# A change to a kernel

A Trainium2 kernel in raw Bass. Each change is traced through the code before it is run; then its result is given, and at the end why.

## The inputs

From the reference program:

~~~python
D_MODEL = 1024
BATCH = 1
SEQ = 1024
DEPTH = 1
D_MIX = D_MODEL
D_SGU = D_MIX // 2
SGU_GROUPS = 4
SGU_GROUP_DIM = D_SGU // SGU_GROUPS
CHUNK = 128
N_HEADS = 8
HEAD_DIM = (D_MIX - D_SGU) // N_HEADS
N_KV_HEADS = 2
GQA_GROUP = N_HEADS // N_KV_HEADS
ROT_DIM = HEAD_DIM // 4
ROPE_THETA = 500000.0
IDX_HEADS = 8
IDX_DIM = 64
TOPK_MAX = 256
Q_BLOCK = 128
D_FF = 4 * D_MODEL
EPS = 1e-6
COL_SIZES = (D_SGU, D_SGU,
             N_HEADS * HEAD_DIM,
             N_KV_HEADS * HEAD_DIM,
             N_KV_HEADS * HEAD_DIM,
             IDX_HEADS * IDX_DIM,
             IDX_DIM,
             IDX_HEADS)
D_IN = sum(COL_SIZES)
_first_inputs = first_inputs
_narrow_inputs = first_inputs
RWKV_WIDTH = D_MODEL // 2
RWKV_HEAD = 64
RWKV_HEADS = RWKV_WIDTH // RWKV_HEAD
DECAY_LORA = 64
AAA_LORA = 64
GATE_LORA = 128
LNX_EPS = 64e-5
DECAY_SCALE = math.exp(-0.5)
SSM_WIDTH = D_MODEL // 2
SSM_GROUP = 16
SSM_GROUPS = SSM_WIDTH // SSM_GROUP
SSM_STATE = 64
def setup_inputs(seed=0):
    out = dict(first_inputs(seed))
    for name, value in second_inputs(seed + 1).items():
        if name != "x":
            out[name + "_2"] = value
    return out
def setup_inputs(seed=0):
    import zlib
    import numpy as np
    out = dict(_drawn_inputs(seed))
    spreads = {}
    factors = {}
    for name, (base, spread) in spreads.items():
        noise = np.random.default_rng([zlib.crc32(name.encode()), seed]).standard_normal(out[name].shape)
        drawn = base * np.exp(spread * noise) if base else spread * noise
        out[name] = __import__('jax').numpy.asarray(drawn.astype(out[name].dtype))
    for name, factor in factors.items():
        out[name] = (out[name] * factor).astype(out[name].dtype)
    return out
~~~

## The kernel

This version passes the check below. Parts that the changes do not touch are left out, as marked.

~~~python
from contextlib import ExitStack, nullcontext
import numpy as np
import concourse.bass as bass
from concourse import mybir
P = 128
S = 1024
D = 1024
HALF = 512
KT = D // P
NT = S // P
D_SGU = 512
HEADS = 8
# ... lines 13 to 20 left out
GATE_TILES = 16
SSM_TILES = 16
RING = 4
# ... lines 24 to 61 left out
        self.sem = nc.alloc_semaphore(name) if ctx is None else ctx.enter_context(nc.semaphore(name))
# ... lines 63 to 67 left out
        self.sem, self.of, self.base, self.every = of.sem, of, base, every
# ... lines 69 to 72 left out
        self.nc, self.ctx, self.dram = nc, ctx, dram
        self.names, self.shared, self.passing = {}, {}, None
        self.ring_order, self.ring_turn = [], 0
        self.psum = ctx.enter_context(nc.psum_tensor("psum", [P, 8, HALF], F32))
        self.ring = self.sbuf(ctx, "weight_ring", [P, RING, KT * P])
# ... lines 78 to 82 left out
        self.slab_loaded = [self.flag(f"slab_loaded_{i}") for i in range(RING)]
        self.slab_used = self.flag("slab_used")
        self.slab_high = self.flag("slab_high")
        self.slab_split = self.flag("slab_split")
        self.tile_high = self.flag("tile_high")
        self.tile_split = self.flag("tile_split")
        self.part_free = self.flag("part_free")
        self.acc_free = self.flag("acc_free")
        self.posted = self.flag("posted")
# ... lines 92 to 104 left out
    def sbuf(self, ctx, name, shape, dt=F32):
        n = self.names[name] = self.names.get(name, 0) + 1
        return ctx.enter_context(self.nc.sbuf_tensor(name if n == 1 else f"{name}_{n}", shape, dt))
# ... lines 108 to 110 left out
    def twin(self, ctx, name, shape):
        with ExitStack() as passing:
            operand = self.sbuf(passing, name + "_operand", shape, F32R)
        return self.sbuf(ctx, name, shape), operand
# ... lines 115 to 125 left out
    def stay_busy(self, pe, bank, times):
        for _ in range(times):
            pe.matmul(self.psum[:, bank, 0:P], self.const("ident"), self.const("ident"), start=True, stop=True)
# ... lines 129 to 132 left out
    def col(self, name, t=0, n=1):
        at = COL_AT[name][0] + t
        return self.cols[:, at:at + n]
    def const(self, name):
        at, n = CONST_AT[name]
# ... lines 138 to 151 left out
    sem, value = chain
# ... lines 153 to 164 left out
    weights, cols = after
# ... lines 166 to 169 left out
def rms_norm(nc, K, ctx, src, tiles, out, gain, bias=None, add=None, size=None, eps="eps",
             side=None, store=None):
    size = size or tiles * P
    with ExitStack() as ctx:
# ... lines 174 to 178 left out
        sq0, used0, root0, scale0, scaled0 = (K.sq_ready.n, K.sq_used.n, K.root_ready.n,
# ... lines 180 to 277 left out
def opening(nc, K, x, of, cos, sin, room, w_val):
# ... lines 279 to 281 left out
    with ExitStack() as ctx:
# ... lines 283 to 294 left out
        used0, loaded0, load0 = K.slab_used.n + RING, [f.n for f in K.slab_loaded], K.load_done.n
        sq0, sq_used0, root0, dve0, act0, pe0 = (f.n for f in (K.sq_ready, K.sq_used, K.root_ready, K.dve_done,
                                                               K.act_done, K.pe_done))
        _, after = K.turn_of_ring()
        by_pe = [s for s in range(FIRST_BY_PE, LATER) if (s - FIRST_BY_PE) % 2 == 0 or s > FIRST_BY_PE + 2 * (ALTERNATE - 1)]
        by_dve = [s for s in range(LATER) if s not in by_pe]
        at = {}
# ... lines 302 to 308 left out
        with nc.Block(no_gpsimd_drain=True) as block:
            @block.sync
            def _(sp):
# ... lines 312 to 322 left out
                weights, cols = after
# ... lines 324 to 419 left out
            def _(act):
# ... lines 421 to 434 left out
                act.activation(root, psum[:, 4:6, :].rearrange("p b f -> p (b f)"), ACT.Ln, scale=1.0 / D,
                               bias=K.col("eps")).then_inc(K.root_ready.sem, 1)
# ... lines 437 to 460 left out
ROT_ORDER = (9, 5, 6, 7, 8, 0, 1, 2, 3, 4)
# ... lines 462 to 473 left out
def rotate_and_score(nc, K, x, parts, rot, cos, sin, packed, partner, score, val, w_idx, w_val, bits):
    N = 10
    weights = [K.dram["w_rot"][t] for t in ROT_ORDER]
    high, low = parts
    psum = K.psum
    used0, loaded0 = K.slab_used.n + RING, [f.n for f in K.slab_loaded]
    ahead, after = K.turn_of_ring()
# ... lines 481 to 485 left out
    with ExitStack() as ctx:
        w_high = K.sbuf(ctx, "weight_high", [P, 2, KT * P], F32R)
        w_low = K.sbuf(ctx, "weight_low", [P, 2, KT * P], F32R)
# ... lines 489 to 514 left out
        with nc.Block(no_gpsimd_drain=True) as block:
# ... lines 516 to 656 left out
            def _(dve):
                def split_w(t):
                    dve.wait_ge(K.slab_high.sem, high0 + t + 1)
                    dve.tensor_tensor(out=w_low[:, t % 2, :], in0=K.ring[:, t % RING, :],
                                      in1=w_high[:, t % 2, :].bitcast(F32), op=ALU.subtract).then_inc(K.slab_split.sem, 1)
# ... lines 662 to 690 left out
                def add_mod(q):
                    n, k = divmod(q, KT)
                    if q < FIRST_BY_RING:
                        slab = slots[q % 4]
                        dve.wait_ge(landed[q % 4].sem, landed0[q % 4] + 16 * (q // 4 + 1))
                    else:
                        m = q - FIRST_BY_RING
                        slab = K.ring[:, 2 + m % 2, :]
# ... lines 699 to 759 left out
def select_and_gate(nc, K, parts, merged, score, bits, rot, found, cos, sin, packed):
    high, low = parts
# ... lines 762 to 769 left out
    ahead, after = K.turn_of_ring()
    assert ahead
    with ExitStack() as ctx:
# ... lines 773 to 777 left out
        w_high = K.sbuf(ctx, "weight_high", [P, 2, KT * P], F32R)
        w_low = K.sbuf(ctx, "weight_low", [P, 2, KT * P], F32R)
# ... lines 780 to 788 left out
        bias = K.sbuf(ctx, "b_spatial", [P, 4, P])
# ... lines 790 to 797 left out
        used0, loaded0, load0 = K.slab_used.n, [f.n for f in K.slab_loaded], K.load_done.n
# ... lines 799 to 808 left out
        with nc.Block(no_gpsimd_drain=True) as block:
# ... lines 810 to 832 left out
            def _(pe):
# ... lines 834 to 857 left out
                def gate(t):
# ... lines 859 to 1168 left out
def attend(nc, K, rot, val, never, found, out, gated):
    LOGITS, TURNED, VALUES = 4, 2, 0
    COPIES, SUMS = 4, 4
# ... lines 1172 to 1182 left out
    def due(at, first, every):
        a, rest = divmod(at - first, every)
# ... lines 1185 to 1187 left out
    with ExitStack() as ctx:
# ... lines 1189 to 1193 left out
        low = K.sbuf(ctx, "minus_max", [P, 2, HEADS])
# ... lines 1195 to 1245 left out
        with nc.Block(no_gpsimd_drain=True) as block:
# ... lines 1247 to 1361 left out
            def _(act):
                def exponentials(i):
# ... lines 1364 to 1368 left out
                    act.activation(logit[:, i % COPIES, 0:n], logit[:, i % COPIES, 0:n], ACT.Exp, scale=-1.0,
                                   bias=low[:, a % 2, u:u + 1], accum_out=total[:, a % SUMS, u:u + 1]) \
# ... lines 1371 to 1406 left out
            def _(dve):
# ... lines 1408 to 1483 left out
                    for a in due(i, STORE, HEADS):
                        store(a)
                K.dve_done.n = c.n
        for f, n in ((gated_squared, 1), (gated_summed, 1), (gated_rooted, 2), (gated_normed, 4), (K.pool_done, 2)):
            f.n += n
def mix_and_ffn(nc, K, x_twin, room_twin, hid_twin, weights, x_from, w_up, w_down, gain, bias, first, x_dram, kept, out=None, shared_block=None):
    OUTS, MIX, PAIRS, STEPS = 4, 2 * KT, FT // 2, 56
    SLOTS, REC = 6, 7 * HALF
    x_kept, p1_kept_dram, hid_dram, s2_dram = kept
    ahead, after = K.turn_of_ring()
    assert ahead
    halves = (slice(0, HALF), slice(HALF, S))
    (x, x_operand), (room, room_operand), (hid_b, hid_operand) = x_twin, room_twin, hid_twin
    psum = K.psum
    ones = K.const("ones")
    used0, loaded0 = K.slab_used.n + RING, [f.n for f in K.slab_loaded]
    def plain(at):
        return at.bitcast(F32)
    def tiles(buf, i, n=1):
        return buf[:, i * HALF:(i + n) * HALF]
# ... lines 1504 to 1538 left out
    with ExitStack() as ctx:
# ... lines 1540 to 1544 left out
        source = [(pair_high, pair_low), (late_operand[:, 0:KT * HALF], late_operand[:, KT * HALF:2 * KT * HALF])]
# ... lines 1546 to 1556 left out
        def term(buf, plain_buf, i):
            low = slice((8 * i + 4) * HALF, (8 * i + 8) * HALF)
            return buf[:, 8 * i * HALF:(8 * i + 4) * HALF], buf[:, low], plain_buf[:, low]
# ... lines 1560 to 1576 left out
        (w_rounded, w_split, pair_rounded, pair_split) = K.slab_high, K.slab_split, K.tile_high, K.tile_split
# ... lines 1578 to 1610 left out
        def mix_bank(i):
            return psum[:, 1 + i % 3, :]
# ... lines 1613 to 1623 left out
        def wait_used(eng, n):
            if n < MIX:
                eng.wait_ge(K.slab_used.sem, used0 + n + 1)
            elif n == MIX:
                wait_product(eng, "p1", 0)
            else:
                wait_product(eng, "p2", n - MIX - 1)
# ... lines 1631 to 1643 left out
                return j - 4 - KT
            deep = 2 if first and j < begin[Y_0A] else 4
            return j - deep if j >= deep else None
        def wait_record(eng, i):
            if i >= 2:
                wait(eng, record_stored[i % 2], 32 * (i // 2))
        def w_high(n):
            return parts_operand[:, (n % 2) * KT * P:(n % 2 + 1) * KT * P]
        def w_low(n):
            return parts_operand[:, (2 + n % 2) * KT * P:(3 + n % 2) * KT * P]
        def down_weights(n):
            at = 2 * HALF if steps[n][0] == "p65" else 0
            return w_raw[n % 3][:, at:at + 2 * HALF]
        def residual(h, t):
            return x[:, t, halves[h]]
        NORMED, AHEAD = OPERANDS + 5 + STEPS, SLABS + 2 * PAIRS + STEPS
        def next_high(h, t):
            return x_operand[:, t, halves[h]]
        def next_low(h, t):
            return hid_operand[:, 2 * t + h, :]
        def next_w(n):
# ... lines 1665 to 1667 left out
        with nc.Block(no_gpsimd_drain=True) if shared_block is None else nullcontext(shared_block) as block:
            @block.sync
            def _(sp):
                def load(n):
                    slot = n % RING
                    wait(sp, w_split, n - RING + 1)
                    if n < MIX:
                        sp.dma_start(K.ring[:, slot, :], weights[n % KT]).then_inc(K.slab_loaded[slot].sem, 16)
# ... lines 1676 to 1707 left out
                def load_w(n):
# ... lines 1709 to 1721 left out
                    if what in ("p1", "p2", "p4"):
                        at = {"p1": 0, "p2": 8, "p4": 24}[what]
                        sp.dma_start(to[:, 0:2 * HALF], w_down[at + u]).then_inc(sem, 16)
                    elif what == "p65":
                        at = slice((u % 2) * HALF, (u % 2 + 1) * HALF)
                        sp.dma_start(tiles(to, 1), w_down[24 + u // 2][:, at]).then_inc(sem, 16)
                        sp.dma_start(tiles(to, 2), w_down[16 + u // 2][:, at]).then_inc(sem, 16)
                        sp.dma_start(tiles(to, 0), w_down[u // 2][:, at]).then_inc(sem, 16)
                    elif what == "p7":
                        sp.dma_start(to[:, 0:2 * HALF], w_down[u]).then_inc(sem, 16)
                        sp.dma_start(to[:, 2 * HALF:4 * HALF], w_down[16 + u]).then_inc(sem, 16)
                    else:
# ... lines 1734 to 1738 left out
                        sp.dma_start(to[:, 2 * HALF:4 * HALF], w_down[8 + u]).then_inc(sem, 16)
                def load_h(n):
# ... lines 1741 to 1746 left out
                    elif n == 1:
# ... lines 1748 to 1753 left out
                    if what == "p65":
                        sp.dma_start(to, hid_dram[u][:, slot * HALF:(slot + 2) * HALF]).then_inc(h_loaded[n % 4].sem, 16)
                    else:
# ... lines 1757 to 1762 stand in the diff
                for n in range(RING + 1, MIX + RING + 1):
                    load(n)
                    if n == MIX + 2:
                        keep_x(0)
                for m in range(PAIRS + 1):
                    if MIX + RING + 1 + m <= MIX + PAIRS:
                        load(MIX + RING + 1 + m)
# ... lines 1770 to 1798 left out
                for n in range(STEPS):
# ... lines 1800 to 1805 left out
                    if 50 <= n < 50 + RING and after is not None:
                        slab, cols = n - 50, after[1]
                        sp.dma_start(K.ring[:, slab, 0:cols], after[0][slab]).then_inc(K.slab_loaded[slab].sem, 16)
                    if n == 54 and not first:
                        for t in range(OUTS):
                            wait(sp, scaled, t + 1)
                            sp.dma_start(out[:, t, halves[1]], tiles(written[1], t)).then_inc(K.store_done.sem, 16)
                if first:
                    sp.wait_ge(added.sem, added0 + 3 * KT)
                    sp.dma_start(x_dram[:, :, halves[1]], x[:, :, halves[1]]).then_inc(later_x_stored.sem, 16)
                    for t in range(KT):
                        sp.wait_ge(added.sem, added0 + 3 * KT + t + 1)
                        sp.dma_start(x_dram[:, t, halves[0]], x[:, t, halves[0]]).then_inc(stored.sem, 16)
# ... lines 1819 to 1821 left out
                else:
                    for t in range(OUTS, KT):
                        wait(sp, scaled, t + 1)
                        sp.dma_start(out[:, t, halves[1]], tiles(written[1], t)).then_inc(K.store_done.sem, 16)
                    for t in range(KT):
                        wait(sp, scaled, KT + t + 1)
                        sp.dma_start(out[:, t, halves[0]], tiles(written[0], t)).then_inc(K.store_done.sem, 16)
                    wait(sp, K.store_done, 32 * KT)
            @block.tensor
            def _(pe):
                def sum_of(bank, of, begins=True, ends=True):
                    return pe.matmul(psum[:, bank, :], ones, of, start=begins, stop=ends)
                def mix(half, t, inside=None):
# ... lines 1835 to 1837 left out
                        wait(pe, mix_squared if first else added, i - 2)
                    for k in range(KT):
                        if t == 0:
                            wait(pe, pair_split, half * KT + k + 1)
                        at = slice(k * P, (k + 1) * P)
                        high, low = source[half]
                        for m, (w, h) in enumerate(((w_high(i), high), (w_high(i), low), (w_low(i), high))):
                            mm = pe.matmul(mix_bank(i), w[:, at], tiles(h, k), start=(k == 0 and m == 0),
                                           stop=(k == KT - 1 and m == 2))
                        if k == KT // 2 and inside:
                            inside()
                    mm.then_inc(K.slab_used.sem, 1)
                def mix_first_two():
                    high, low = source[0]
                    def term(i, k, w, h, start=False, stop=False):
                        return pe.matmul(mix_bank(i), w[:, k * P:(k + 1) * P], tiles(h, k), start=start, stop=stop)
                    def terms_of_high(i, ks, w, opens=False):
                        for k in ks:
                            if i == 0 and opens:
                                wait(pe, pair_rounded, k + 1)
                            term(i, k, w, high, start=opens and k == 0)
                    def terms_of_low(i, ks):
                        for k in ks:
                            if i == 0:
                                wait(pe, pair_split, k + 1)
                            mm = term(i, k, w_high(i), low, stop=k == KT - 1)
                        return mm
                    wait(pe, w_rounded, 1)
                    terms_of_high(0, range(3), w_high(0), True)
                    wait(pe, w_split, 1)
                    terms_of_high(0, range(3), w_low(0))
                    for k in range(3, KT):
                        terms_of_high(0, (k,), w_high(0), True)
                        terms_of_high(0, (k,), w_low(0))
                    terms_of_low(0, range(4))
                    wait(pe, w_rounded, 2)
                    terms_of_high(1, range(KT), w_high(1), True)
                    wait(pe, w_split, 2)
                    terms_of_high(1, range(6), w_low(1))
# ... lines 1877 to 1879 left out
                def sum_given(half):
                    wait(pe, mix_added, KT * (half + 1))
                    sum_of(6 + half, given[:, halves[half]]).then_inc(summed.sem, 1)
# ... lines 1883 to 1889 left out
                def sum_squares(bank, group, begins=True, idle=0):
                    many = SQUARES[group][1]
                    for i in range(many):
                        j = begin[group] + i
                        K.stay_busy(pe, 4, idle)
                        wait(pe, sq_made, j + 1)
                        sum_of(bank, sq_at(j), begins=begins and i == 0, ends=i == many - 1).then_inc(sq_summed.sem, 1)
                def pass_over(bank, w_parts, at, of, i, opens, closes, resumed):
                    (high, low), (h, l) = w_parts, of
                    for m, (w, r) in enumerate(((high, h), (high, l), (low, h))):
                        mm = pe.matmul(bank, w[:, at:at + P], tiles(r, i), start=opens and m == 0,
                                       stop=closes and m == 2, skip_group_check=resumed)
                    return mm
                def early(what, m):
                    w_at, k0, slab = (HALF, 0, m) if what == "p1" else (0, KT // 2, m + 1)
                    w = w_high(slab), w_low(slab)
                    for k in range(OUTS):
                        if what == "p1" and m == 0:
                            pe.wait_ge(pair_split.sem, split0 + k + 1)
                        if what == "p2" and m == 0:
                            pe.wait_ge(pair_split.sem, split0 + OUTS + k + 1)
# ... lines 1911 to 1921 left out
                def down(what, n, u):
# ... lines 1923 to 1932 left out
                    base, opens = {"p1": (0, u == 0), "p2": (OUTS, u == 0), "p7": (0, False), "p4": (0, False),
                                   "p3": (OUTS, False)}[what]
                    for t in range(OUTS):
# ... lines 1936 to 1940 left out
                            wait(pe, c_added, OUTS + t + 1)
                        for kk in range(2):
# ... lines 1943 to 1949 stand in the diff
                        mix(1, 0, lambda: sum_given(0))
                    elif first and i in (12, 13):
# ... lines 1952 to 1954 left out
                for m in range(PAIRS + 1):
                    wait(pe, w_split, MIX + m + 1)
# ... lines 1957 to 2012 left out
            def _(act):
# ... lines 2014 to 2021 left out
                def log_of(to, bank):
                    logs.append(to)
                    act.activation(to, psum[:, bank, :], ACT.Ln, scale=1.0 / D, bias=K.col("eps")).then_inc(log_made.sem, 1)
# ... lines 2025 to 2029 left out
                    root_of(which[0])
                def round_normed(h, t, count):
                    wait(act, h_made, 2 * KT + count + 1)
                    act.activation(next_high(h, t), hid_b[:, 2 * t + h, :], ACT.Copy).then_inc(pair_rounded.sem, 1)
                def round_source(half, k):
                    act.activation(tiles(source[half][0], k), room[:, k, halves[half]], ACT.Copy).then_inc(pair_rounded.sem, 1)
                def round_w(n):
                    act.wait_ge(K.slab_loaded[n % RING].sem, landed(n))
                    wait(act, w_split, 2)
                    wait_used(act, n - 2)
                    act.activation(w_high(n), K.ring[:, n % RING, :], ACT.Copy).then_inc(w_rounded.sem, 1)
                def square_output(i):
# ... lines 2042 to 2044 left out
                    if first:
                        wait_used(act, i)
                        act.activation(hid_b[:, 2 * t + half, :], mix_bank(i), ACT.Copy)
                        of = mix_bank(i)
# ... lines 2049 to 2058 left out
                def round_h(k):
# ... lines 2060 to 2065 left out
                    ins.then_inc(pair_rounded.sem, 1)
                def shift_h(half, k):
                    if half == 0:
                        act.wait_ge(pair_split.sem, split0 + k + 1)
# ... lines 2070 to 2155 left out
                    wait(act, h_loaded[n % 4], 16 * (n // 4 + 1))
                    act.activation(sets[n % 2][2], h_raw[n % 4], ACT.Copy).then_inc(dh_rounded.sem, 1)
                def keep_y(to, n, tile0):
# ... lines 2159 to 2165 stand in the diff
                        square_output(i - 1)
                    if 1 <= i and i + 1 < (15 if first else 16):
                        round_w(i + 1)
# ... lines 2169 to 2172 left out
                    if i == KT:
                        wait(act, summed, 1)
                        root(((root_o_up if first else root_x_up)[:, halves[0]], 6))
# ... lines 2176 to 2354 left out
            def _(dve):
                def rest(high, low, of):
                    return dve.tensor_tensor(out=low, in0=of, in1=plain(high), op=ALU.subtract)
                def split_w(n):
                    dve.wait_ge(K.slab_loaded[n % RING].sem, landed(n))
                    if n >= 2:
                        wait_used(dve, n - 2)
                    dve.tensor_copy(w_high(n), K.ring[:, n % RING, :]).then_inc(w_rounded.sem, 1)
                    rest_of_w(n)
                def rest_of_w(n):
                    wait(dve, w_rounded, n + 1)
                    rest(w_high(n), w_low(n), K.ring[:, n % RING, :]).then_inc(w_split.sem, 1)
# ... lines 2367 to 2383 left out
                def add_square(group, i, to, opens):
                    j = begin[group] + i
                    wait(dve, sq_made, j + 1)
                    if opens:
                        dve.tensor_copy(to, sq_at(j)).then_inc(acc_added.sem, 1)
                    else:
                        wait(dve, acc_added, takers[j][1] - 1)
                        dve.tensor_tensor(out=to, in0=to, in1=sq_at(j), op=ALU.add).then_inc(acc_added.sem, 1)
                def rest_of_source(half, k):
                    high, low = source[half]
                    wait(dve, pair_rounded, half * KT + k + 1)
                    rest(tiles(high, k), tiles(low, k), room[:, k, halves[half]]).then_inc(pair_split.sem, 1)
                def add_to_x(i):
                    half, t = i // KT, i % KT
                    if t == 0:
                        on, of = ((K.load_done, load0), (residual_late, residual_late.n))[half]
                        dve.wait_ge(on.sem, of + 16)
                    wait_used(dve, i)
                    to = residual(half, t)
                    dve.tensor_tensor(out=to, in0=to, in1=mix_bank(i), op=ALU.add).then_inc(added.sem, 1)
                def add_output_square(i):
                    of, to = tiles(stage, i % 2), given[:, halves[i // KT]]
# ... lines 2406 to 2425 left out
                def rest_of_first_h(k):
                    dve.wait_ge(pair_rounded.sem, rounded0 + k + 1)
# ... lines 2428 to 2505 left out
                def rest_of_down(n):
                    whi, wlo, hhi, hlo = sets[n % 2]
                    wait(dve, dw_rounded, n + 1)
                    rest(whi, wlo, down_weights(n)).then_inc(dw_split.sem, 1)
                    wait(dve, dh_rounded, n + 1)
                    rest(hhi, hlo, h_raw[n % 4]).then_inc(dh_split.sem, 1)
# ... lines 2512 to 2517 left out
                def write_out(h, t):
                    dve.scalar_tensor_tensor(out=tiles(written[h], t), in0=residual(h, t), scalar=K.col("norm_f_g", t),
                                             in1=root_x_down[:, halves[h]], op0=ALU.mult, op1=ALU.mult).then_inc(scaled.sem, 1)
                def output_of(h, t):
                    if h == 0 and t >= OUTS:
                        return psum[:, t - OUTS, :]
# ... lines 2524 to 2530 stand in the diff
                        split_w(1)
                for i in range(MIX):
# ... lines 2533 to 2771 left out
def shift_and_features(nc, K, h, parts, parts_dram, decay_dram, gate_dram, mag, s5_dram, w_ahead, block):
    dram = K.dram
    high, low = parts
    gate, bonus = h[:, 0:WT, :], h[:, WT:2 * WT, :]
    N = SHIFT_TILES + GATE_TILES
    psum = K.psum
    used0, loaded0 = K.slab_used.n + RING, [f.n for f in K.slab_loaded]
# ... lines 2779 to 2782 left out
    ahead, after = K.turn_of_ring()
# ... lines 2784 to 2803 left out
    with ExitStack() as ctx:
        def buf(name, shape):
            return K.sbuf(ctx, name, list(shape))
        w_high = K.sbuf(ctx, "weight_high", [P, 2, KT * P], F32R)
        w_low = K.sbuf(ctx, "weight_low", [P, 2, KT * P], F32R)
# ... lines 2809 to 2815 left out
        M, B = SSM_TILES, BLOCK
        dt, are, small, em, theta, turns, cos, sin, half, t0, t1, nr, ar, ai, rden, cr, ci = (
            buf(n, (P, M)) for n in (
                "dt", "are", "dt_are", "expm1", "theta", "theta_turns", "cos_theta", "sin_theta", "sin_half", "s5_t0",
                "s5_t1", "nr", "abar_re", "abar_im", "rden", "coef_re", "coef_im"))
# ... lines 2821 to 2829 left out
        rest = flat[:, 2 * M * P + 2 * M * PW * 16:]
# ... lines 2831 to 2881 left out
        with nullcontext():
            @block.vector
            def _(dve):
# ... lines 2885 to 2888 left out
                def split_w(n):
                    dve.wait_ge(K.slab_loaded[n % RING].sem, loaded0[n % RING] + 16 * (n // RING + 1))
                    wait_used(dve, n - 2)
                    split(dve, (K.slab_high.sem, high0 + n + 1), K.ring[:, n % RING, :], w_high[:, n % 2, :],
                          w_low[:, n % 2, :]).then_inc(K.slab_split.sem, 1)
# ... lines 2894 to 2912 left out
                    done(("before", j, g), dve.tensor_tensor(out=tmp[:, g, :], in0=run[:, g, :], in1=rate[:, g, :],
                                                             op=ALU.subtract))
# ... lines 2915 to 3272 left out
                        pe.wait_ge(act_sem, act_at["gate", j - 2, g])
# ... lines 3274 to 3334 left out
                                pe.wait_ge(act_sem, act_at["gate", WT - 1, 1])
# ... lines 3336 to 3366 left out
                    act.wait_ge(pe_sem, pe_at["gate", j, g])
# ... lines 3368 to 3381 left out
                    act.wait_ge(dve_sem, dve_at["before", j, g])
# ... lines 3383 to 3490 left out
        low = buf("a_low", (P, H, CH))
# ... lines 3492 to 4123 left out
PW = BLOCK + 1
N_MASKS = (N_R - S) // P
def u2_tokens(nc, K, parts, room, con, decay, decay_dram, block):
    high, low = parts
    used0, loaded0 = K.slab_used.n, [f.n for f in K.slab_loaded]
    ahead, after = K.turn_of_ring()
    assert ahead and WT == RING
    with ExitStack() as ctx:
        K.sbuf(ctx, "gates_under_way", [P, 2 * S - 18 * CH])
        w_high = K.sbuf(ctx, "u_weight_high", [P, WT, KT * P], F32R)
        K.sbuf(ctx, "table_under_way", [P, 7, S])
        w_low = K.sbuf(ctx, "u_weight_low", [P, WT, KT * P], F32R)
# ... lines 4136 to 4216 left out
    at = {}
# ... lines 4218 to 4256 left out
        tiles = slice(4 * four, 4 * four + 4)
# ... lines 4258 to 4280 left out
        tiles = slice(4 * four, 4 * four + 4)
# ... lines 4282 to 4296 left out
def rwkv_output(nc, K, out, y, parts, w_parts, g_a, gate_dram, s5, s5_dram, u_dram, last_tile, ssm, block):
    N, B = KT, BLOCK
    _, table, q, win_t, toeplitz = s5
    win_dram, table_dram, q_dram, lag_dram = s5_dram
    weights = K.dram["w_rwkv_proj"]
    psum = K.psum
    used0, loaded0 = K.slab_used.n + RING, [f.n for f in K.slab_loaded]
    high0, split0, tile0, xhigh0 = K.slab_high.n, K.slab_split.n, K.tile_split.n, K.tile_high.n
    free0, gated0, load0, pool0 = K.acc_free.n + 2, K.posted.n + 2, K.load_done.n, K.pool_done.n
    ahead, after = K.turn_of_ring()
# ... lines 4307 to 4311 left out
    with nullcontext():
        landed = [K.shared_flag(f"landed_{n}") for n in range(4)]
        landed0 = [f.n for f in landed]
        def w_high(n):
            return w_parts[:, proj_slot(n, 0), :]
        def w_low(n):
            return w_parts[:, proj_slot(n, 1), :]
# ... lines 4319 to 4322 left out
        def source(g, k):
# ... lines 4324 to 4333 left out
        with nullcontext():
# ... lines 4335 to 4371 left out
            def _(pe):
                def term(n, g, k, w, x, start=False, stop=False):
                    return pe.matmul(banks(n)[:, g, :], w(n)[:, k * P:(k + 1) * P], x(g, k), start=start, stop=stop)
# ... lines 4375 to 4427 left out
            def _(dve):
                def split_w(n):
                    dve.wait_ge(K.slab_loaded[n % RING].sem, loaded0[n % RING] + 16 * (n // RING + 1))
                    wait_used(dve, n - 2)
                    split(dve, (K.slab_high.sem, high0 + n + 1), K.ring[:, n % RING, 0:WT * P], w_high(n),
                          w_low(n)).then_inc(K.slab_split.sem, 1)
# ... lines 4434 to 4478 left out
def ssm_blocks(nc, K, s5, ssm, y, block):
    mag, table, q, win_t, toeplitz = s5
    N, B, QUADS = SSM_TILES, BLOCK, SSM_TILES // 4
    psum = K.psum
    with ExitStack() as ctx:
# ... lines 4484 to 4488 left out
        at, turned_u, x, u_copied, out_ready = (ssm[n] for n in ("at", "turned_u", "x", "u_copied", "out_ready"))
        last_four = {"outputs_ready": out_ready, "y_made": y_made}
        table_landed, q_landed = K.shared_flag("landed_2"), K.shared_flag("landed_3")
        with nullcontext():
# ... lines 4493 to 4549 left out
            def _(act):
                def copy_out(four):
                    if four == 0:
                        act.wait_ge(K.posted.sem, K.posted.n + 2)
# ... lines 4554 to 4569 left out
                last_four["make_y"] = make_y
                for four in range(QUADS):
                    copy_out(four)
                    if four < QUADS - 1:
                        make_y(four)
# ... lines 4575 to 4581 stand in the diff
    high0, split0, xhigh0, tile0 = K.slab_high.n, K.slab_split.n, K.tile_high.n, K.tile_split.n
    loaded0 = [f.n for f in K.slab_loaded]
# ... lines 4584 to 4586 left out
    weights = [K.dram["w_glu"][n // 2 + KT * (n % 2)] for n in range(N)]
    ahead, after = K.turn_of_ring()
    assert ahead
    def bias(t, half):
        return K.col("b_glu", t + half * KT)
    def halves(x):
        return x.rearrange("p (b f) -> p b f", b=2)
    with ExitStack() as ctx:
        stage = K.sbuf(ctx, "sigmoid", [P, 2, S])
        w_high = K.sbuf(ctx, "weight_high", [P, 2, width], F32R)
        w_low = K.sbuf(ctx, "weight_low", [P, 2, width], F32R)
# ... lines 4598 to 4603 stand in the diff
        with nullcontext():
            @block.sync
            def _(sp):
                def load_gate(q):
                    sp.dma_start(gate[:, 2 * q:2 * q + 2, :], gate_dram[:, 2 * q:2 * q + 2, :]).then_inc(landed[q].sem, 16)
                sp.wait_ge(out_ready, 2 * WT)
                load_gate(0)
                for n in range(RING, N):
# ... lines 4612 to 4614 left out
                    sp.dma_start(K.ring[:, n % RING, 0:width], weights[n]).then_inc(K.slab_loaded[n % RING].sem, 16)
                prefetch(sp, K, after, used0, N)
            @block.tensor
            def _(pe):
# ... lines 4619 to 4621 left out
                def slab(n):
                    if n >= ACCS:
                        pe.wait_ge(K.acc_free.sem, accfree0 + n - ACCS + 1)
# ... lines 4625 to 4630 left out
                def first_slab():
                    for k in range(WT):
                        pe.wait_ge(K.tile_high.sem, xhigh0 + k + 1)
                        if k == 0:
                            pe.wait_ge(K.slab_high.sem, high0 + 1)
# ... lines 4636 to 4645 left out
                def last_slab():
                    pe.wait_ge(K.acc_free.sem, accfree0 + LAST - ACCS + 1)
                    pe.wait_ge(K.slab_split.sem, split0 + N)
                    for h in range(2):
                        for k in range(WT):
                            for m, (left, x) in enumerate(((w_high, high), (w_high, low), (w_low, high))):
                                mm = product(LAST, h, k, left, x, k == 0 and m == 0, k == WT - 1 and m == 2)
                        mm.then_inc(K.slab_used.sem if h else half_ready, 1)
                first_slab()
                for n in range(1, LAST):
                    slab(n)
                last_slab()
# ... lines 4658 to 4663 stand in the diff
                    round_tile(act, K, k, ys, high)
                last_four["make_y"](WT - 1)
                act.wait_ge(y_made, 2 * WT)
                round_tile(act, K, WT - 1, ys, high)
                for n in range(LAST):
                    t = n // 2
                    act.wait_ge(K.slab_used.sem, used0 + RING + n + 1)
                    if n % 2 == 0:
                        act.activation(halves(yb[:, t, :]), acc(n), ACT.Identity, bias=bias(t, 0)).then_inc(K.acc_free.sem, 1)
                    else:
                        if t >= 2:
# ... lines 4675 to 4680 stand in the diff
                act.wait_ge(K.slab_used.sem, used0 + RING + N)
                act.activation(stage[:, 1, HALF:S], acc(LAST)[:, 1, :], ACT.Sigmoid, bias=bias(KT - 1, 1)) \
                    .then_inc(K.acc_free.sem, 1)
            @block.vector
            def _(dve):
                def split_slab(n):
                    dve.wait_ge(K.slab_loaded[n % RING].sem, loaded0[n % RING] + 16 * (n // RING + 1))
                    if n >= 2:
                        dve.wait_ge(K.slab_used.sem, used0 + RING + n - 1)
                    split(dve, (K.slab_high.sem, high0 + n + 1), K.ring[:, n % RING, 0:width], w_high[:, n % 2, :],
                          w_low[:, n % 2, :]).then_inc(K.slab_split.sem, 1)
                def gate_value(t):
                    dve.wait_ge(landed[t // 2].sem, landed0[t // 2] + 16)
                    dve.wait_ge(K.acc_free.sem, accfree0 + 2 * t + 1)
                    dve.tensor_tensor(out=yb[:, t, :], in0=yb[:, t, :], in1=gate[:, t, :], op=ALU.mult).then_inc(gated, 1)
# ... lines 4696 to 4706 left out
                rest_of_tile(dve, K, xhigh0, WT - 1, ys, high, low)
                for n in range(LAST):
# ... lines 4709 to 4711 left out
                        gate_value(n // 2)
                    else:
                        dve.wait_ge(K.acc_free.sem, accfree0 + n + 1)
# ... lines 4715 to 4720 stand in the diff
                    (K.tile_high, WT), (K.tile_split, WT)) + tuple((f, 16) for f in landed):
        f.n += many
    for slot in range(RING):
        K.slab_loaded[slot].n += 16 * (N // RING)
def build(nc, dram):
    with ExitStack() as ctx:
        K = Core(nc, ctx, dram)
        full, narrow = KT * P, WT * P
        K.ring_order = [
            (dram["w_ada"], full), ([dram["w_rot"][t] for t in ROT_ORDER], full), (dram["w_v"], full),
            (dram["w_out"], full), ([dram["w_shift"][t] for t in SHIFT_ORDER], full), (dram["w_u2"], full),
            (dram["w_rwkv_proj"], narrow), ([dram["w_glu"][n // 2 + KT * (n % 2)] for n in range(2 * KT)], narrow),
            (dram["w_out2"], full),
        ]
        K.passing = []
        x_t = dram["x"].rearrange("(t p) s -> p t s", p=P)
        merged, merged_operand = K.twin(ctx, "merged", [P, KT, S])
# ... lines 4738 to 4755 left out
        kept = [[nc.dram_tensor(f"{name}_{n}", shape, F32).ap() for name, shape in (
# ... lines 4757 to 4759 left out
        shared = ExitStack()
        block = shared.enter_context(nc.Block(no_gpsimd_drain=True))
        with ExitStack() as mid:
# ... lines 4763 to 4769 left out
            gate_dram = nc.dram_tensor("ssm_gate_dram", (GATE_TILES, P, S), F32).ap()
# ... lines 4771 to 4773 left out
            gate, bonus = merged[:, 0:WT, :], merged[:, WT:2 * WT, :]
# ... lines 4775 to 4780 left out
        with ExitStack() as sm:
            y = K.sbuf(sm, "y", [P, WT, S])
            with ExitStack() as rw:
                M = SSM_TILES
# ... lines 4785 to 4790 left out
                room = s5_room[:, 0:KT * S].rearrange("p (t s) -> p t s", t=KT)
# ... lines 4792 to 4797 left out
                states = K.ring[:, :, WT * P:2 * WT * P].rearrange("p (b o) (s f) -> p b o s f", b=2, s=4)
                u_place, u_rows = [u_early], y[:].rearrange("p t (n f) -> p (t n) f", f=P)
                ssm = ssm_steps(nc, K, s5, u_rows, (u_place, turned, run, states))
                with ExitStack() as inner:
                    first_half = K.pair(inner, "y_first_half", [P, WT, HALF])
                    g_a = K.sbuf(inner, "g_a", [P, 4, S])
                    y_parts = first_half, K.pair(inner, "y_second_half", [P, WT, HALF])
                    rwkv_output(nc, K, merged, y, y_parts, w_proj, g_a, gate_dram, s5, s5_dram, u_dram, last_tile, ssm,
                                block)
# ... lines 4807 to 4820 stand in the diff
    return np.ascontiguousarray(
        w.reshape(k // (kt * P), kt, P, n // P, P).transpose(3, 0, 2, 1, 4)).reshape(-1, P, kt * P)
def k_slabs(w, n):
# ... lines 4824 to 4833 left out
        at, n = CONST_AT[name]
# ... lines 4835 to 4888 left out
        at = R_AT[name][0] + i * m.shape[1]
# ... lines 4890 to 4895 left out
        block = (r // (2 * n) == c // (2 * n)) & (r // n == c // n + 1)
# ... lines 4897 to 4920 left out
def kernel(**inputs):
# ... lines 4922 to 4925 left out
    dram = {k[3:]: nc.dram_tensor(k, a.shape, mybir.dt.from_np(a.dtype), kind="ExternalInput").ap()
            for k, a in arrays.items()}
    name, shape = _OUT
    dram["out"] = nc.dram_tensor(name, shape, F32, kind="ExternalOutput").ap()
# ... lines 4930 to 4932 left out
~~~

## The check

Each version is built for the chip and then run in the instruction-level simulator with its race detector on. The run must end, and the outputs must be finite and agree with the reference within bounds. A version can fail by a data race, a semaphore race, a deadlock, NaN or inf, wrong values, a read of memory that it has not written, or a refusal by the build. The simulator fills memory that was never written with NaN and refuses most reads of bytes that still belong to an earlier tile.

## Change 1, to the kernel above

~~~diff
--- before.py
+++ after.py
@@ -1757,6 +1757,8 @@
                         sp.dma_start(to.rearrange("p (k f) -> p k f", k=2),
                                      hid_dram[2 * u:2 * u + 2, :, slot * HALF:(slot + 1) * HALF].rearrange("k p f -> p k f")) \
                             .then_inc(h_loaded[n % 4].sem, 16)
+                if not first:
+                    sp.wait_ge(K.posted.sem, K.posted.n + 2)
                 sp.dma_start(x[:, :, halves[0]], x_from[:, :, halves[0]]).then_inc(K.load_done.sem, 16)
                 load(RING)
                 sp.dma_start(x[:, :, halves[1]], x_from[:, :, halves[1]]).then_inc(residual_late.sem, 16)
@@ -1943,7 +1945,11 @@
                             mm = pass_over(psum[:, base + t, :], (whi, wlo), kk * HALF + t * P, (hhi, hlo), kk, opens and kk == 0,
                                            last and kk == 1, what not in ("p1", "p2"))
                         mm.then_inc(tile_ended.sem, 1)
-                K.stay_busy(pe, 0, 2)
+                if first:
+                    K.stay_busy(pe, 0, 2)
+                else:
+                    K.stay_busy(pe, 7, 2)
+                    pe.wait_ge(K.acc_free.sem, K.acc_free.n + 2)
                 mix_first_two()
                 for i in range(2, MIX):
                     if i == KT:
@@ -2159,7 +2165,9 @@
                     for t in range(OUTS):
                         wait(act, tile_ended, (tiles_by[n - 1] if n else 0) + t + 1)
                         act.activation(tiles(to, t), psum[:, t, :], ACT.Copy).then_inc(y_kept.sem, 1)
-                for k in range(KT):
+                if not first:
+                    act.wait_ge(K.posted.sem, K.posted.n + 2)
+                for k in range(0 if first else EARLY_SOURCES, KT):
                     round_source(0, k)
                 for i in range(MIX):
                     if i == KT:
@@ -2524,7 +2532,10 @@
                     return tiles((y11, (y12, y22)[t // OUTS])[h], t % OUTS)
                 def add_second(h, t, count):
                     add_scaled(h, t, output_of(h, t), 40, count, tmp_down, root_o_down, ALU.add if t < OUTS else ALU.subtract)
-                split_w(0)
+                if first:
+                    split_w(0)
+                else:
+                    rest_of_w(0)
                 for k in range(KT):
                     rest_of_source(0, k)
                     if k == 3:
@@ -4575,7 +4586,8 @@
     table_landed.n += 16
     q_landed.n += 16
     return last_four
-def combine(nc, K, ya, yb, ys, gate, gate_dram, last_four, block):
+EARLY_SOURCES = 6
+def combine(nc, K, ya, yb, ys, gate, gate_operand, gate_dram, last_four, block):
     N, ACCS, width = 2 * KT, 3, WT * P
     LAST = N - 1
     used0, accfree0, post0 = K.slab_used.n, K.acc_free.n + 2, K.posted.n + 2
@@ -4598,6 +4610,8 @@
         high, low = K.pair(ctx, "ys", [P, WT, S])
         gated, mixed, half_ready, half_passed = (K.flag(n).sem for n in (
             "glu_gated", "glu_mixed", "last_half_ready", "last_half_passed"))
+        next_source = gate_operand[:, KT // 2:KT, :].rearrange("p t s -> p (t s)")
+        next_w = high.rearrange("p t s -> p (t s)")[:, 0:KT * P]
         def acc(n):
             return psum[:, 2 * (n % ACCS):2 * (n % ACCS) + 2, :]
         out_ready, y_made = last_four["outputs_ready"], last_four["y_made"]
@@ -4658,6 +4672,10 @@
                 K.stay_busy(pe, 7, 5)
             @block.scalar
             def _(act):
+                def round_next(k):
+                    act.wait_ge(K.posted.sem, post0 + (KT - 2 if k < 4 else KT - 1))
+                    act.activation(next_source[:, k * HALF:(k + 1) * HALF], ya[:, k, 0:HALF], ACT.Copy) \
+                        .then_inc(K.tile_high.sem, 1)
                 act.wait_ge(out_ready, 2 * WT)
                 act.wait_ge(y_made, 2 * (WT - 1))
                 for k in range(WT - 1):
@@ -4675,6 +4693,12 @@
                             act.wait_ge(K.posted.sem, post0 + t - 1)
                         act.activation(halves(stage[:, t % 2, :]), acc(n), ACT.Sigmoid, bias=bias(t, 1)) \
                             .then_inc(K.acc_free.sem, 1)
+                    if n == LAST - 3:
+                        for k in range(4):
+                            round_next(k)
+                    elif n == LAST - 1:
+                        for k in range(4, EARLY_SOURCES):
+                            round_next(k)
                 act.wait_ge(K.posted.sem, post0 + KT - 2)
                 act.wait_ge(half_ready, 1)
                 act.activation(stage[:, 1, 0:HALF], acc(LAST)[:, 0, :], ACT.Sigmoid, bias=bias(KT - 1, 1)).then_inc(half_passed, 1)
@@ -4715,6 +4739,9 @@
                         mix(n // 2, slice(0, S), n // 2 + 1).then_inc(K.posted.sem, 1)
                 dve.wait_ge(half_passed, 1)
                 mix(KT - 1, slice(0, HALF), KT)
+                dve.wait_ge(K.slab_used.sem, used0 + RING + N)
+                dve.wait_ge(K.slab_loaded[0].sem, loaded0[0] + 16 * (N // RING + 1))
+                dve.tensor_copy(next_w, K.ring[:, 0, :]).then_inc(K.slab_high.sem, 1)
                 dve.wait_ge(K.acc_free.sem, accfree0 + N)
                 mix(KT - 1, slice(HALF, S), KT + 1).then_inc(K.posted.sem, 1)
     for f, many in ((K.slab_used, N), (K.acc_free, N), (K.posted, KT), (K.slab_high, N), (K.slab_split, N),
@@ -4807,14 +4834,14 @@
                 u_place.append(K.sbuf(rw, "u_by_block", [P, 2, M // 2, P]))
                 last_four = ssm_blocks(nc, K, s5, ssm, y, block)
             yb = K.sbuf(sm, "yb", [P, KT, S])
-            g_b = K.sbuf(sm, "g_b", [P, KT, S])
-            combine(nc, K, merged, yb, y, g_b, gate_dram[KT:2 * KT].rearrange("t p s -> p t s"), last_four, block)
-            shared.close()
+            g_b, g_b_operand = K.twin(sm, "g_b", [P, KT, S])
+            combine(nc, K, merged, yb, y, g_b, g_b_operand, gate_dram[KT:2 * KT].rearrange("t p s -> p t s"), last_four, block)
         with ExitStack() as last:
             x4 = K.twin(last, "x4", [P, KT, S])
             hidden = K.twin(last, "hidden_upper", [P, FT // 2, HALF])
             mix_and_ffn(nc, K, x4, (merged, merged_operand), hidden, dram["w_out2"], x3, dram["w_ff_up"], dram["w_ff_down"],
-                      lambda t: K.col("norm2_g", t), None, False, None, kept[1], dram["out"].rearrange("(t p) s -> p t s", p=P))
+                      lambda t: K.col("norm2_g", t), None, False, None, kept[1], dram["out"].rearrange("(t p) s -> p t s", p=P), block)
+        shared.close()
 _OUT = ("out_dram", (D, S))
 def slabs(w, kt):
     k, n = w.shape
~~~

### Trace

1. Hunks in order.
- H1: sync in `mix_and_ffn`, second call, waits `posted >= posted.n + 2` before loading `x`.
- H2: PE warm-up moves to bank 7; new wait `acc_free >= acc_free.n + 2`.
- H3: ScalarE waits on `posted`; `round_source(0, k)` runs only for k = 6, 7.
- H4: VectorE `split_w(0)` becomes `rest_of_w(0)`.
- H5: `EARLY_SOURCES = 6`, new argument `gate_operand`.
- H6: views `next_source` (tiles 4..7 of `g_b_operand`) and `next_w` (first 1024 columns of `ys` high).
- H7: `round_next(k)` writes `next_source`, reads `ya[:, k, 0:HALF]`, increments `tile_high`.
- H8: k = 0..3 issued at n = 12, k = 4, 5 at n = 14.
- H9: VectorE copies ring slot 0 into `next_w`, increments `slab_high`.
- H10: `g_b` becomes a twin; the block stays open through `mix_and_ffn`.

2. Values of the new waits. `post0 = posted.n + 2` before `combine`; eight mixes post, and `.n` grows by `KT`. So `posted.n + 2` afterwards equals `post0 + 8`, the last mix. Likewise `acc_free.n + 2 = accfree0 + 16`, the last sigmoid. Both are reachable, and both mark the end of `combine` on that engine.

3. Counts on `tile_high`. `round_next` adds six increments, while the closing tuple still holds `(K.tile_high, WT)`. The `.n` seen by `mix_and_ffn` therefore sits six below the semaphore: k = 0..5 are counts 1..6, `round_source(0, 6)` and `(0, 7)` are 7 and 8. `wait(pe, pair_rounded, k + 1)` then matches tile k. All increments come from ScalarE in order. `slab_high`: 16 splits plus the H9 copy give `.n + 1`, which meets `wait(dve, w_rounded, 1)` in `rest_of_w(0)` and `wait(pe, w_rounded, 1)`. The counts agree.

4. `round_next` reading `ya`. Mix t posts `post0 + t + 1`. For k < 4 the wait is `post0 + 6` (mixes 0..5 done); for k = 4, 5 it is `post0 + 7`. Tile k ≤ 5 of `ya` is complete in both.

5. `round_next` overwriting gate bytes. Column range k·512 of `next_source` lies in gate tile 4 + k // 2: k = 0, 1 in tile 4, k = 2, 3 in tile 5, k = 4, 5 in tile 6. `gate_value(t)` reads `gate[:, t, :]` on VectorE before mix t. Tiles 4, 5 are covered by `post0 + 6`, tile 6 by `post0 + 7`. The body of `mix` is left out; its third argument looks like a wait count. The gate loads were waited on by `gate_value` first. Sources 6, 7 land in tile 7 only after H3's wait `post0 + 8`. Closed by those waits, given that the twin aliases `g_b`.

6. Can H8 deadlock? At n = 12 ScalarE waits for mix 5, issued by VectorE at n = 11 after `acc_free >= accfree0 + 12`, already given. Slab splits issued near it need `slab_used` for earlier slabs, which need earlier `acc_free`. At n = 14 the wait is for mix 6 (n = 13), needing `accfree0 + 14`, given. PE's `last_slab` needs `accfree0 + 13`, given before the n = 12 pause. No cycle.

7. H9. `slab_used >= used0 + RING + 16` means PE has finished every read of `high`; matmuls complete in program order per the Trainium skill, TensorE: Matmul & The Clock Gate. Slot 0 loads: slabs 0, 4, 8, 12 reach `loaded0 + 64`, the prefetch `+80 = 16·(4+1)`. That equals what `.n` plus 16 means to the next phase. VectorE's own `rest_of_tile` reads of `high` precede PE's use through `tile_split`. No wait is missing.

8. Who writes the bytes the second `mix_and_ffn` reads first? `terms_of_high(0, ..)` reads `w_high(0)` = `parts_operand[:, 0:1024]` and `tiles(pair_high, k)`; `rest_of_w(0)` reads `plain(w_high(0))`. After the change no line writes these under those names before these reads, tiles 6 and 7 of `pair_high` aside: the others are written as `ys` high and as `g_b_operand`. Addresses: `sm` holds `y` (16 KiB), `yb` (32), `g_b` (32), so `g_b` tiles 4..7 span 64..80 KiB from the base. `last` holds `x4` (32 KiB) and `hidden_upper` (16·512·4 = 32 KiB), ending at 64 KiB, where the local buffers begin. `ys` high follows `stage`, `w_high`, `w_low` (8 + 4 + 4 KiB) at 96 KiB, if lines 4584..4597 allocate nothing else. The views thus fit a layout with `pair_high` at 64 KiB and the weight parts at 96 KiB; the defining lines 1540..1544 are left out.

9. Is that cross-name read refused? The simulator refuses most reads of bytes belonging to an earlier tile. `twin` itself exists so that bytes written under the plain name are read under an F32R alias, and `rwkv_output` receives `w_parts` from outside. How ownership applies to these raw tensors the Trainium skill does not say. If `pair_high` and `parts_operand` are fresh tensors, the reads meet data written under an earlier name; this remains an open risk, not shown by a printed line.

10. Removed block boundary: the waits that went with it. Sync: `x` (0..32 KiB) overlaps `y` and `yb` tiles 0..3; H1 waits for the last mix, which follows PE's end and ScalarE's last sigmoid. `load(RING)` waits `w_split` 1, i.e. `rest_of_w(0)`, the last reader of slot 0. ScalarE: H3's wait orders its writes after all VectorE work of `combine`. PE: bank 7 is not an `acc` bank (0..5) and was used by `stay_busy(pe, 7, 5)`; banks 1..3 for mixes are written only after the last sigmoid through H2.

11. VectorE has no new wait in `mix_and_ffn`. `rest_of_w(0)` writes `w_low(0)`, 2048 columns into the parts, about 104 KiB, inside `ys` high, whose readers finished by H9's `slab_used` wait. `rest_of_source(0, 0)` writes `pair_low` tile 0, about 80 KiB, which is `stage[:, 0, :]`, last read by mix 6. Tiles 2, 3 overlap `stage[:, 1, :]`, read by the last mix on the same engine. `rest_of_source(0, k)` also reads `room[:, k, 0:512]` for k ≤ 5; ScalarE's `posted` wait before its `pair_rounded` increment covers those mix writes. For k = 6, 7 H3 does. The remaining pair is a same-engine write after read on `stage[:, 1]`; the Trainium skill, VectorE: DVE Perf Modes, warns of read-after-write only, and whether `mix` waits for its read of `stage` stands in the lines left out. ScalarE's last sigmoid write there is covered by `accfree0 + N`.

12. Operands: ScalarE Copy and VectorE copy into F32R SBUF views match `round_source` and `split_w`; shapes [128, 512] and [128, 1024]. The twin adds no lasting space.

13. Weighing. Counts, banks and waits close on printed lines, and the addresses fit the views. No fault is certain. The riskiest accesses are the first reads of `w_high(0)` and `pair_high`, ordered by `wait(pe, w_rounded, 1)` and `pair_rounded`, but written under another name; next comes the same-engine overwrite of `stage[:, 1]`, if `mix` does not wait for its read. The forecast is a pass, with a refused stale-tile read as the leading alternative.

Verdict before the run: it passes the check (chance of passing: 50 in 100).

### Result

The version read memory that it had not written, or went out of bounds.

~~~text
RuntimeError: Attempt to read data for sbuf tensor weight_parts_operand_2 (id: 157) accessed memory that's potentially conflicting with
  - ys_high (line 107, 
~~~

## Why change 1 failed

Another version passed the same check. Against the failing version (the hunks that bear on the fault; one other is left out):

~~~diff
--- before.py
+++ after.py
@@ -1486,7 +1486,7 @@
                 K.dve_done.n = c.n
         for f, n in ((gated_squared, 1), (gated_summed, 1), (gated_rooted, 2), (gated_normed, 4), (K.pool_done, 2)):
             f.n += n
-def mix_and_ffn(nc, K, x_twin, room_twin, hid_twin, weights, x_from, w_up, w_down, gain, bias, first, x_dram, kept, out=None, shared_block=None):
+def mix_and_ffn(nc, K, x_twin, room_twin, hid_twin, weights, x_from, w_up, w_down, gain, bias, first, x_dram, kept, out=None, shared_block=None, begun=None):
     OUTS, MIX, PAIRS, STEPS = 4, 2 * KT, FT // 2, 56
     SLOTS, REC = 6, 7 * HALF
     x_kept, p1_kept_dram, hid_dram, s2_dram = kept
@@ -1647,7 +1647,11 @@
         def wait_record(eng, i):
             if i >= 2:
                 wait(eng, record_stored[i % 2], 32 * (i // 2))
+        def source_high(half, k):
+            return tiles(begun[0] if begun and half == 0 and k < EARLY_SOURCES else source[half][0], k)
         def w_high(n):
+            if begun and n == 0:
+                return begun[1]
             return parts_operand[:, (n % 2) * KT * P:(n % 2 + 1) * KT * P]
         def w_low(n):
             return parts_operand[:, (2 + n % 2) * KT * P:(3 + n % 2) * KT * P]
@@ -1842,27 +1846,26 @@
                         if t == 0:
                             wait(pe, pair_split, half * KT + k + 1)
                         at = slice(k * P, (k + 1) * P)
-                        high, low = source[half]
+                        high, low = source_high(half, k), tiles(source[half][1], k)
                         for m, (w, h) in enumerate(((w_high(i), high), (w_high(i), low), (w_low(i), high))):
-                            mm = pe.matmul(mix_bank(i), w[:, at], tiles(h, k), start=(k == 0 and m == 0),
+                            mm = pe.matmul(mix_bank(i), w[:, at], h, start=(k == 0 and m == 0),
                                            stop=(k == KT - 1 and m == 2))
                         if k == KT // 2 and inside:
                             inside()
                     mm.then_inc(K.slab_used.sem, 1)
                 def mix_first_two():
-                    high, low = source[0]
                     def term(i, k, w, h, start=False, stop=False):
-                        return pe.matmul(mix_bank(i), w[:, k * P:(k + 1) * P], tiles(h, k), start=start, stop=stop)
+                        return pe.matmul(mix_bank(i), w[:, k * P:(k + 1) * P], h, start=start, stop=stop)
                     def terms_of_high(i, ks, w, opens=False):
                         for k in ks:
                             if i == 0 and opens:
                                 wait(pe, pair_rounded, k + 1)
-                            term(i, k, w, high, start=opens and k == 0)
+                            term(i, k, w, source_high(0, k), start=opens and k == 0)
                     def terms_of_low(i, ks):
                         for k in ks:
                             if i == 0:
                                 wait(pe, pair_split, k + 1)
-                            mm = term(i, k, w_high(i), low, stop=k == KT - 1)
+                            mm = term(i, k, w_high(i), tiles(source[0][1], k), stop=k == KT - 1)
                         return mm
                     wait(pe, w_rounded, 1)
                     terms_of_high(0, range(3), w_high(0), True)
@@ -2038,7 +2041,7 @@
                     wait(act, h_made, 2 * KT + count + 1)
                     act.activation(next_high(h, t), hid_b[:, 2 * t + h, :], ACT.Copy).then_inc(pair_rounded.sem, 1)
                 def round_source(half, k):
-                    act.activation(tiles(source[half][0], k), room[:, k, halves[half]], ACT.Copy).then_inc(pair_rounded.sem, 1)
+                    act.activation(source_high(half, k), room[:, k, halves[half]], ACT.Copy).then_inc(pair_rounded.sem, 1)
                 def round_w(n):
                     act.wait_ge(K.slab_loaded[n % RING].sem, landed(n))
                     wait(act, w_split, 2)
@@ -2398,9 +2401,8 @@
                         wait(dve, acc_added, takers[j][1] - 1)
                         dve.tensor_tensor(out=to, in0=to, in1=sq_at(j), op=ALU.add).then_inc(acc_added.sem, 1)
                 def rest_of_source(half, k):
-                    high, low = source[half]
                     wait(dve, pair_rounded, half * KT + k + 1)
-                    rest(tiles(high, k), tiles(low, k), room[:, k, halves[half]]).then_inc(pair_split.sem, 1)
+                    rest(source_high(half, k), tiles(source[half][1], k), room[:, k, halves[half]]).then_inc(pair_split.sem, 1)
                 def add_to_x(i):
                     half, t = i // KT, i % KT
                     if t == 0:
@@ -4611,7 +4613,8 @@
         gated, mixed, half_ready, half_passed = (K.flag(n).sem for n in (
             "glu_gated", "glu_mixed", "last_half_ready", "last_half_passed"))
         next_source = gate_operand[:, KT // 2:KT, :].rearrange("p t s -> p (t s)")
-        next_w = high.rearrange("p t s -> p (t s)")[:, 0:KT * P]
+        above_parts = 10 * HALF
+        next_w = K.sbuf(ctx, "next_weight", [P, above_parts + KT * P], F32R)[:, above_parts:]
         def acc(n):
             return psum[:, 2 * (n % ACCS):2 * (n % ACCS) + 2, :]
         out_ready, y_made = last_four["outputs_ready"], last_four["y_made"]
@@ -4749,6 +4752,7 @@
         f.n += many
     for slot in range(RING):
         K.slab_loaded[slot].n += 16 * (N // RING)
+    return next_source, next_w
 def build(nc, dram):
     with ExitStack() as ctx:
         K = Core(nc, ctx, dram)
@@ -4835,12 +4839,12 @@
                 last_four = ssm_blocks(nc, K, s5, ssm, y, block)
             yb = K.sbuf(sm, "yb", [P, KT, S])
             g_b, g_b_operand = K.twin(sm, "g_b", [P, KT, S])
-            combine(nc, K, merged, yb, y, g_b, g_b_operand, gate_dram[KT:2 * KT].rearrange("t p s -> p t s"), last_four, block)
+            begun = combine(nc, K, merged, yb, y, g_b, g_b_operand, gate_dram[KT:2 * KT].rearrange("t p s -> p t s"), last_four, block)
         with ExitStack() as last:
             x4 = K.twin(last, "x4", [P, KT, S])
             hidden = K.twin(last, "hidden_upper", [P, FT // 2, HALF])
             mix_and_ffn(nc, K, x4, (merged, merged_operand), hidden, dram["w_out2"], x3, dram["w_ff_up"], dram["w_ff_down"],
-                      lambda t: K.col("norm2_g", t), None, False, None, kept[1], dram["out"].rearrange("(t p) s -> p t s", p=P), block)
+                      lambda t: K.col("norm2_g", t), None, False, None, kept[1], dram["out"].rearrange("(t p) s -> p t s", p=P), block, begun)
         shared.close()
 _OUT = ("out_dram", (D, S))
 def slabs(w, kt):
~~~

The check's stated rule decides the case: the simulator refuses most reads of bytes that still belong to an earlier tile, and it refused this one. Before the change, `split_w(0)` wrote `w_high(0)` through `dve.tensor_copy(w_high(n), K.ring[:, n % RING, :])`. The change calls `rest_of_w(0)` instead and moves the copy into `combine`: `dve.tensor_copy(next_w, K.ring[:, 0, :])`, where `next_w` is a view of the `ys` `high` tensor. The readers still use `parts_operand[:, 0:1024]`, the tensor `weight_parts_operand_2`, which nothing has written yet; the message names `ys_high` as the conflicting tensor. It names no instruction: the read is likely `plain(high)` in `rest_of_w(0)` or the first matmul of `terms_of_high`, which both wait for `w_rounded` count 1 (the matmul also for `pair_rounded`).

The repair adds `return next_source, next_w`, passes the pair as `begun`, and makes `w_high(0)` return `begun[1]`, now a view of a tensor of its own, `next_weight`. Writer and readers share one handle, which cures the fault: nothing depends on two allocations coinciding. The repair also moves the bytes: `above_parts` puts 10 * 512 columns in front of the view, and the shared handle without that move was not run. The other first read that the trace suspected, source tiles 0..5 written as `next_source` but read as `source[0][0]`, is by the code the same fault (not run to failure); `source_high` removes it.

Whether a chip is harmed is unsettled: the waits order the accesses, so the data would be right if both views start at the same address, and the allocating lines are left out.

The trace in hindsight. Step 8 found the fault: "After the change no line writes these under those names". Step 9 reduced it to an open risk: "`twin` itself exists so that bytes written under the plain name are read under an F32R alias". The body of `twin` does allocate the two names one after the other in the same place, but that bytes written under one may be read under the other was assumed. The printed `split_w` and `round_source` write under the name later read, and `plain(at)` is only `at.bitcast(F32)` of that same tensor. The condition "If `pair_high` and `parts_operand` are fresh tensors" hardly needed an unseen line: the call discards any result of `combine`, and neither `ys` `high` nor `g_b_operand` is among the arguments of the `mix_and_ffn` call, so only something carried in `K` could make reader and writer the same tensor, and no printed line does that. The check's description states the refusal outright, so the silence of the skill pages was beside the point. Step 13's "No fault is certain" was therefore false. The address sums of 64, 80 and 96 KiB in `combine` add up on the printed allocations, while the places of `pair_low` and of the weight parts (80, 96 and 104 KiB) rest on lines left out; in any case matching addresses do not satisfy the rule.

To carry over. When a first write moves into an earlier phase, check that the handle it writes is passed to the later phase and used by every first reader. Two allocations that happen to share an address are still different tensors to the simulator, which refuses most reads through one of bytes written through the other.
